# A change to a kernel

A Trainium2 kernel in Tile. Each change is traced through the code before it is run; then its result is given, and at the end why.

## The inputs

From the reference program:

~~~python
D_MODEL = 1024
BATCH = 1
SEQ = 256
DEPTH = 2
N_MEM = 256
EPS = 1e-6
A_WIDTH = D_MODEL // 2
A_CONV = 3
B_HEADS = 8
B_HEAD_DIM = D_MODEL // (2 * B_HEADS)
DILATED_PATTERN = ((128, 1), (512, 4), (2048, 16))
C_HEADS = 8
C_HEAD_DIM = D_MODEL // C_HEADS
C_CONV = 4
C_CHUNK = 64
X_HEADS = 4
X_HEAD_DIM = 64
D_FF = 2816
N_EXPERTS = 8
TOP_K = 2
D_FF_EXPERT = D_FF // 2
N_EVEN = (DEPTH + 1) // 2
N_ODD = DEPTH // 2
N_META = 16
BLOCK = 128
D_INNER = 2 * D_MODEL
SSD_HEAD_DIM = 64
SSD_HEADS = D_INNER // SSD_HEAD_DIM
SSD_GROUPS = 8
SSD_HEADS_PER_GROUP = SSD_HEADS // SSD_GROUPS
SSD_STATE = 128
CONV_WIDTH = 4
CONV_DIM = D_INNER + 2 * SSD_GROUPS * SSD_STATE
ATTN_HEAD_DIM = 64
ATTN_Q_HEADS = D_MODEL // ATTN_HEAD_DIM
ATTN_KV_HEADS = ATTN_Q_HEADS // 4
ATTN_REP = ATTN_Q_HEADS // ATTN_KV_HEADS
D_ATTN = ATTN_Q_HEADS * ATTN_HEAD_DIM
D_KV = ATTN_KV_HEADS * ATTN_HEAD_DIM
WINDOW = 128
ROPE_THETA = 10000.0
N_BRANCH = 2
D_FF_2 = 4 * D_MODEL
def setup_inputs(seed=0):
    out = dict(first_inputs(seed))
    for name, value in second_inputs(seed + 1).items():
        if name != "x":
            out[name + "_2"] = value
    return out
def setup_inputs(seed=0):
    import zlib
    import numpy as np
    out = dict(_drawn_inputs(seed))
    spreads = {}
    factors = {'norm_xattn': 8.0,
     'ev_k_norm': 2.894,
     'xa_q_norm': 2.935,
     'norm1_g_2': 3.955,
     'b_gate_2': 8.0,
     'conv_b_2': 8.0,
     'd_skip_2': 64.0,
     'ssd_norm_g_2': 5.996,
     'q_norm_g_2': 8.0,
     'k_norm_g_2': 8.0,
     'sinks_2': 26.243,
     'norm2_g_2': 2.953}
    for name, (base, spread) in spreads.items():
        noise = np.random.default_rng([zlib.crc32(name.encode()), seed]).standard_normal(out[name].shape)
        drawn = base * np.exp(spread * noise) if base else spread * noise
        out[name] = jnp.asarray(drawn.astype(out[name].dtype))
    for name, factor in factors.items():
        out[name] = (out[name] * factor).astype(out[name].dtype)
    return out
~~~

## The kernel

This version passes the check below. Parts that the changes do not touch are left out, as marked.

~~~python
import numpy as np
import concourse.bass as bass
from concourse import mybir
F32 = mybir.dt.float32
F32R = mybir.dt.float32r
AF = mybir.ActivationFunctionType
ALU = mybir.AluOpType
AX = mybir.AxisListType
P = 128
D = 1024
T1 = 256
META = 16
T2 = 272
EPS = 1e-6
BIG = 1e30
WCOLS = 2048
COMMON = {
    "acc": (T2, 1), "sq": (T2, 2), "hn": (T2, 2), "rb": (T2, 1), "hsq": (T2, 2), "cv": (T2, 2), "sth": (T2, 2),
    "W": (512, 2), "rsv": (72, 3), "rtok": (4, 2), "hst": (24, 4), "den": (16, 2), "am": (16, 6), "gain2": (1, 4),
    "xt": (2 * T2, 24),
}
RINGS_A = {
# ... lines 23 to 25 left out
RINGS_B = {
# ... lines 27 to 30 left out
RINGS_C = {
# ... lines 32 to 40 left out
C_SCALE = 128 ** -0.5
B1 = [(0, 128), (128, 128)]
B2 = [(0, 16), (16, 128), (144, 128)]
BV = [(0, 72), (72, 72), (144, 128)]
def _tiles(w, cols, c):
    k = w.shape[0]
    w = w[:, cols]
    n = w.shape[1]
    return np.ascontiguousarray(
        w.reshape(k // P, P, n // c, c).transpose(2, 1, 0, 3).reshape(n // c, P, (k // P) * c))
def _ktiles(w, kk):
    k, n = w.shape
    return np.ascontiguousarray(
        w.reshape(k // P // kk, kk, P, n).transpose(0, 2, 1, 3).reshape(k // P // kk, P, kk * n))
def _half(w, parts):
    return np.stack([_tiles(b, np.arange(w.shape[1]), P) for b in np.split(w, parts, axis=0)])
def _fm(x):
    t, d = x.shape
    return np.ascontiguousarray(x.reshape(t, d // P, P).transpose(2, 1, 0))
def _col(v):
    return np.ascontiguousarray(v.reshape(-1, P).T)
def _rep(v):
    return np.tile(v[None, :], (P, 1))
def _two(v):
    return np.tile(v, 2)[:, None]
class Pack:
    def __init__(self):
        self.parts, self.off, self.n = [], {}, 0
    def add(self, name, a):
        a = np.asarray(a, np.float32).reshape(P, -1)
        self.off[name] = (self.n, a.shape[1])
        self.n += a.shape[1]
        self.parts.append(a)
    def array(self):
        return np.ascontiguousarray(np.concatenate(self.parts, axis=1))
def consts():
# ... lines 77 to 92 left out
    p.add("iota", np.tile(i[None, :], (P, 1)))
    e = np.arange(8)
    p.add("before", np.tile((e[None, :] < e[:, None]).reshape(1, 64), (P, 1)))
# ... lines 96 to 98 left out
    t = np.arange(T2)
    half = 32
    freq = (np.float32(10000.0) ** (-np.arange(half, dtype=np.float32) / np.float32(half))).astype(np.float32)
    ang = (t.astype(np.float32)[:, None] * freq[None, :]).astype(np.float32)
    cos, sin = np.cos(ang).astype(np.float32), np.sin(ang).astype(np.float32)
# ... lines 104 to 109 left out
    p.amask = np.concatenate([add[16:144, :144], add[144:, :], np.tile(add[:16, :16], (8, 1))], axis=1)
    return p
def prep(x):
# ... lines 113 to 131 left out
    a["od_in"] = _tiles(w, np.concatenate([al(P) + P * (2 * i + u) + s for i in range(4) for s in (0, 1024, 2048) for u in range(2)]), 256)
    a["od_gate"] = _tiles(w, 3072 + al(1024), 256)
    a["od_out"] = _ktiles(x["od_w_out"][0], 2)
    a["router"] = _tiles(x["moe_router"][0], al(8), 8)
    gu = np.concatenate([al(256) + 256 * m + o for m in range(5) for o in (0, 1408)] + [al(1280, 1408), al(2688, 2816)])
    a["moe_gu"] = np.stack([_tiles(w, gu, 256) for w in x["moe_w_gu"][0]])
    wd = x["moe_w_down"][0]
    a["moe_down"] = np.stack([_ktiles(w[:1280], 2) for w in wd])
    a["moe_last"] = np.stack([_ktiles(w[1280:], 1) for w in wd])
    a["meta"] = _fm(x["meta_tokens_2"])
    heads = np.array([[4 * (2 * j) + r, 4 * (2 * j + 1) + r] for j in range(2) for r in range(4)]).reshape(-1)
    hcol = (heads[:, None] * 64 + al(64)[None, :]).reshape(-1)
    for l in range(2):
        w = x["w_in_2"][l]
        zo, xo, do, qo = 0, 2048, 6144, 6176
        ko, vo, go = qo + 1024, qo + 1280, qo + 1536
        a[f"k{l}"] = _tiles(w, ko + al(256), 256)
        a[f"v{l}"] = _tiles(w, vo + al(256), 256)
        a[f"q{l}"] = _tiles(w, qo + hcol, 256)
        a[f"dt{l}"] = _tiles(w, do + al(32), 32)
        a[f"ssd{l}"] = _tiles(w, np.concatenate([np.concatenate([
            xo + 256 * g + al(256), xo + 2048 + 128 * g + al(P), xo + 3072 + 128 * g + al(P), zo + 256 * g + al(256)])
            for g in range(8)]), 256)
        a[f"gs{l}"] = _tiles(w, go + al(1024), 256)
        a[f"ga{l}"] = _tiles(w, go + 1024 + al(1024), 256)
        a[f"sd{l}"] = _tiles(x["w_ssd_down_2"][l], al(D), P)
        a[f"ad{l}"] = _tiles(x["w_attn_down_2"][l][hcol], al(D), 256)
        a[f"wo{l}"] = _tiles(x["w_o_2"][l], al(D), 256)
        a[f"up{l}"] = _tiles(x["w_mlp_up_2"][l], al(4096), 256)
        a[f"down{l}"] = _half(x["w_mlp_down_2"][l], 2)
    s = Pack()
    for l in range(2):
        s.add(f"norm1{l}", _col(x["norm1_g_2"][l]))
        s.add(f"norm2{l}", _col(x["norm2_g_2"][l]))
        s.add(f"bgs{l}", _col(x["b_gate_2"][l][:1024]))
        s.add(f"bga{l}", _col(x["b_gate_2"][l][1024:]))
        s.add(f"conv{l}", x["conv_w_2"][l].reshape(4, 32, P).transpose(2, 1, 0))
        s.add(f"convb{l}", _col(x["conv_b_2"][l]))
        s.add(f"dtb{l}", _rep(x["dt_bias_2"][l]))
        s.add(f"alog{l}", _rep(x["a_log_2"][l]))
        s.add(f"dskip{l}", _col(np.repeat(x["d_skip_2"][l], 64)))
        s.add(f"sg{l}", _col(x["ssd_norm_g_2"][l]))
        s.add(f"qg{l}", _two(x["q_norm_g_2"][l]))
        s.add(f"kg{l}", _two(x["k_norm_g_2"][l]))
        s.add(f"sink{l}", _rep(x["sinks_2"][l][heads]))
    for l in range(2):
        for n in ("norm_mix", "norm_xattn", "norm_mem", "norm_ffn"):
            s.add(f"{n}{l}", _col(x[n][l]))
        s.add(f"xqg{l}", _two(x["xa_q_norm"][l]))
        s.add(f"xkg{l}", _two(x["xa_k_norm"][l]))
    s.add("evqg", _two(x["ev_q_norm"][0]))
    s.add("evkg", _two(x["ev_k_norm"][0]))
    s.add("evconv", x["ev_conv"][0].reshape(3, 4, P).transpose(2, 1, 0))
    s.add("odconv", x["od_conv"][0].reshape(4, 24, P).transpose(2, 1, 0))
    s.add("odalog", _rep(x["od_a_log"][0]))
    s.add("oddtb", _rep(x["od_dt_bias"][0]))
    s.add("odog", x["od_o_norm"][0][:, None])
    a["small"] = s.array()
    c = consts()
    a["consts"] = c.array()
    a["l0cnt"], a["l0add"] = c.l0
    a["level"], a["rope"], a["amask"] = c.level, np.ascontiguousarray(c.rope), np.ascontiguousarray(c.amask)
    return a, s.off, c.off
class Net:
    def __init__(self, tc, A, soff, coff, ctx, first):
        self.tc, self.nc, self.A = tc, tc.nc, A
        nc = self.nc
        pool = lambda name, bufs, **k: ctx.enter_context(tc.tile_pool(name=name, bufs=bufs, **k))
        self.const = pool("const", 1)
        self.wraw = pool("wraw", 4)
        self.whi = pool("whi", 4)
        self.wlo = pool("wlo", 4)
        self.psA = pool("psA", 4, space=bass.MemoryType.PSUM)
        self.psB = pool("psB", 4, space=bass.MemoryType.PSUM)
        nc.scalar.add_instruction(mybir.InstLoadActFuncSet(
            name=nc.get_next_instruction_name(), act_func_set_id=0, ins=[], outs=[]))
        self.uid, self.loads, self.rings, self.early = 0, 0, {}, None
        self.h = self.const.tile([P, 8, T2], F32, name="h")
        self.small = self.const.tile([P, A["small"].shape[1]], F32, name="small")
        self.cst = self.const.tile([P, A["consts"].shape[1]], F32, name="cst")
        nc.sync.dma_start(self.h[:, :4, META:], A["x"][:, :4])
        nc.sync.dma_start(self.small, A["small"])
        nc.sync.dma_start(self.h[:, 4:, META:], A["x"][:, 4:])
        self.first = self.load(first, 8)
        nc.sync.dma_start(self.cst, A["consts"])
        self.soff, self.coff = soff, coff
        self.ident, self.ones, self.triu = self.C("ident"), self.C("ones"), self.C("triu")
        self.nhalf = self.const.tile([P, 64], F32, name="nhalf")
        nc.gpsimd.memset(self.nhalf, -0.5)
        self.use(COMMON, pool("common", 1))
    def use(self, rings, pool):
        for tag, (words, bufs) in rings.items():
            self.rings[tag] = (pool, words, bufs)
    def C(self, name):
        o, n = self.coff[name]
        return self.cst[:, o:o + n]
    def S(self, name):
        o, n = self.soff[name]
        return self.small[:, o:o + n]
    def wt(self, shape, tag):
        pool, words, bufs = self.rings[tag]
        self.uid += 1
        t = pool.tile([P, words], F32, name=f"{tag}_{self.uid}", tag=tag, bufs=bufs)
        n = int(np.prod(shape[1:]))
        v = t[:shape[0], :n]
        if len(shape) == 3:
            v = v.rearrange("p (a b) -> p a b", b=shape[2])
        elif len(shape) == 4:
            v = v.rearrange("p (a b c) -> p a b c", b=shape[2], c=shape[3])
        return v
    def xt(self, tag="xt"):
        pool, words, bufs = self.rings[tag]
        self.uid += 1
        return pool.tile([P, 2, T2], F32R, name=f"{tag}_{self.uid}", tag=tag, bufs=bufs)
    def mm(self):
        self.uid += 1
        return self.psA.tile([P, 512], F32, name=f"mm_{self.uid}", tag="mm")
    def sm(self):
        self.uid += 1
        return self.psB.tile([P, 512], F32, name=f"sm_{self.uid}", tag="sm")
    def load(self, ap, kt):
        n = ap.shape[-1]
        c = n // kt
        self.uid += 1
        out = []
        step = kt if n <= WCOLS // 2 else (kt + 1) // 2
        for k0 in range(0, kt, step):
            m = min(kt - k0, step) * c
            self.loads += 1
            if "raw2" in self.rings and self.loads % 2 == 0:
                raw = self.wt([P, m], "raw2")
            else:
                raw = self.wraw.tile([P, WCOLS // 2], F32, name=f"raw_{self.uid}_{k0}", tag="raw")[:, :m]
            self.nc.sync.dma_start(raw, ap[:, k0 * c:k0 * c + m])
            out.append((m // c, c, raw))
        return out
    def weights(self, ap, kt):
        nc = self.nc
        out = []
        for t, c, raw in ap if isinstance(ap, list) else self.load(ap, kt):
            self.uid += 1
            hi = self.whi.tile([P, WCOLS // 2], F32R, name=f"whi_{self.uid}", tag="whi")
            lo = self.wlo.tile([P, WCOLS // 2], F32R, name=f"wlo_{self.uid}", tag="wlo")
            nc.scalar.activation(hi[:, :t * c], raw, AF.Copy)
            nc.vector.tensor_tensor(out=lo[:, :t * c], in0=raw, in1=hi[:, :t * c], op=ALU.subtract)
            out += [(hi[:, i * c:i * c + c], lo[:, i * c:i * c + c]) for i in range(t)]
        return out
    def mm3(self, out, wh, wl, x, t0, t1, start, stop):
        mm = self.nc.tensor.matmul
        mm(out, wh, x[:, 0, t0:t1], start=start, stop=False)
        mm(out, wh, x[:, 1, t0:t1], start=False, stop=False)
        mm(out, wl, x[:, 0, t0:t1], start=False, stop=stop)
    def linear(self, *a, **k):
        for _ in self.steps(*a, **k):
            pass
    def finish(self, steps):
        for _ in steps:
            pass
    def product(self, wk, cols, X, t0, t1):
        ps = [self.mm()[:w, :t1 - t0] for s, w in cols]
        for k, (wh, wl) in enumerate(wk):
            for p, (s, w) in zip(ps, cols):
                self.mm3(p, wh[:, s:s + w], wl[:, s:s + w], X[k], t0, t1, k == 0, k == len(wk) - 1)
        return ps
    def ahead(self, ap, t0, t1):
        def mid(X):
            wk = self.weights(ap, len(X))
            self.early = self.product(wk, [(s, P) for s in range(0, wk[0][0].shape[1], P)], X, t0, t1)
        return mid
    def steps(self, aps, X, t0, t1, evac, m0=0, fresh=False):
        m = m0
        for ap in aps:
            if self.early:
                groups, wk = [None], None
            else:
                wk = self.weights(ap, len(X))
                cols = [(s, min(P, wk[0][0].shape[1] - s)) for s in range(0, wk[0][0].shape[1], P)]
                groups = [cols] if fresh else [[c] for c in cols]
            for cols in groups:
                ps, self.early = self.early or self.product(wk, cols, X, t0, t1), None
                for p in ps:
                    evac(m, p)
                    m += 1
                    yield
            fresh = False
    def linear_tok(self, aps, X, blocks, evac):
        mm = self.nc.tensor.matmul
        kt = len(X)
        for j, ap in enumerate(aps):
            wk = self.weights(ap, kt)
            c = wk[0][0].shape[1]
            for b, (o, n) in enumerate(blocks):
                ps = self.mm()[:n, :c]
                for k, (wh, wl) in enumerate(wk):
                    xh, xl = X[k][:, 0, o:o + n], X[k][:, 1, o:o + n]
                    mm(ps, xh, wh, start=k == 0, stop=False)
                    mm(ps, xl, wh, start=False, stop=False)
                    mm(ps, xh, wl, start=False, stop=k == kt - 1)
                evac(j, b, ps)
    def split(self, dst, src, scale=None):
        nc = self.nc
        if scale is None:
            nc.scalar.activation(dst[:, 0], src, AF.Copy)
            nc.vector.tensor_tensor(out=dst[:, 1], in0=src, in1=dst[:, 0], op=ALU.subtract)
        else:
            nc.scalar.activation(dst[:, 0], src, AF.Copy, scale=scale)
            nc.vector.scalar_tensor_tensor(out=dst[:, 1], in0=src, scalar=scale, in1=dst[:, 0],
                                           op0=ALU.mult, op1=ALU.subtract)
    def rsqrt(self, out, in_, scale, n, eps=EPS):
        nc = self.nc
        V = nc.vector
        t = self.wt([P, 3, n], "rsv")
        v, a, y = (t[:, i, :] for i in range(3))
        V.tensor_scalar(out=v, in0=in_, scalar1=scale, scalar2=eps, op0=ALU.mult, op1=ALU.add)
        if n <= 8:
            nc.gpsimd.tensor_tensor(out=out, in0=v, in1=self.nhalf[:, :n], op=ALU.pow)
            return
        I32 = mybir.dt.int32
        V.tensor_scalar(out=y.bitcast(I32), in0=v.bitcast(I32), scalar1=1, scalar2=None, op0=ALU.logical_shift_right)
        V.tensor_scalar(out=y.bitcast(I32), in0=y.bitcast(I32), scalar1=-1.0, scalar2=float(0x5f3759df),
                        op0=ALU.mult, op1=ALU.add)
        for i in range(3):
            V.scalar_tensor_tensor(out=a, in0=y, scalar=-0.5, in1=y, op0=ALU.mult, op1=ALU.mult)
            V.tensor_tensor(out=a, in0=a, in1=v, op=ALU.mult)
            V.scalar_tensor_tensor(out=out if i == 2 else y, in0=a, scalar=1.5, in1=y, op0=ALU.add, op1=ALU.mult)
    def rms(self, src, gain, T, blocks, pre, both=None, rb=None, mid=None):
        nc = self.nc
        X = [self.xt() for _ in range(8)]
        if pre is None:
            ss = [self.sm()[:, :1] for _ in blocks]
            for k in range(8):
                self.split(X[k][:, :, :T], src[k], gain[:, k:k + 1])
                sq = self.wt([P, T2], "sq")[:, :T]
                nc.scalar.activation(sq, src[k], AF.Square)
                for p, (o, n) in zip(ss, blocks):
                    nc.tensor.matmul(p, sq[:, o:o + P], self.ones[:, 0:1], start=k == 0, stop=k == 7)
            r = self.wt([P, 4], "rtok")
            for b, p in enumerate(ss):
                self.rsqrt(r[:, b:b + 1], p, 1.0 / D, 1)
            return X, None, r
        acc = self.wt([P, T2], "acc")[:, :T]
        if not pre:
            for k in range(8):
                self.split(X[k][:, :, :T], src[k], gain[:, k:k + 1])
        sq0 = None
        for k in range(8):
            sq = self.wt([P, T2], "sq")[:, :T]
            nc.scalar.activation(sq, src[k], AF.Square)
            if k == 0:
                sq0 = sq
            else:
                nc.gpsimd.tensor_tensor(out=acc, in0=sq, in1=sq0 if k == 1 else acc, op=ALU.add)
        if mid is not None:
            mid(X)
        cols = blocks + (both or [])
        ss = self.sm()
        for b, (o, n) in enumerate(cols):
            nc.tensor.matmul(ss[:, b:b + 1], acc[:, o:o + P], self.ones[:, 0:1], start=True, stop=True)
        r = self.wt([P, 4], "rtok")
        self.rsqrt(r[:, :len(cols)], ss[:, :len(cols)], 1.0 / D, len(cols))
        bc = self.sm()[:, :T]
        for b, (o, n) in enumerate(blocks):
            nc.tensor.matmul(bc[:, o:o + n], r[:n, b:b + 1].to_broadcast((n, P)), self.ident[:n, :n],
                             start=True, stop=True)
        if rb is not None:
            nc.scalar.activation(rb, bc, AF.Copy)
        if pre or both is not None:
            Xn = X if both is None else [self.xt() for _ in range(8)]
            for k in range(8):
                hn = self.wt([P, T2], "hn")[:, :T]
                nc.vector.scalar_tensor_tensor(out=hn, in0=src[k], scalar=gain[:, k:k + 1], in1=bc,
                                               op0=ALU.mult, op1=ALU.mult)
                self.split(Xn[k][:, :, :T], hn)
            return X, None if both is None else Xn, r
        rb = self.wt([P, T2], "rb")[:, :T]
        nc.scalar.activation(rb, bc, AF.Copy)
        return X, rb, r
    def head_stats(self, sqs, blocks, scale, row=None):
        nc = self.nc
        nh, nb = 2 * len(sqs), len(blocks)
        ps = self.sm()
        for j, sq in enumerate(sqs):
# ... lines 414 to 417 left out
        r3 = r.rearrange("p (b h) -> p b h", b=nb)
        if row is None:
            self.rsqrt(r, ps[:, :nb * nh], scale, nb * nh)
            return r3
        V = nc.vector
# ... lines 423 to 429 left out
    def head_bcast(self, r, j, blocks):
        nc = self.nc
        ps = self.sm()
        nb = len(blocks)
        w = self.wt([P, nb, P], "W")
        nc.vector.tensor_copy(w.rearrange("p b (a d) -> p b a d", a=2),
                              r[:, :, 2 * j:2 * j + 2].unsqueeze(3).to_broadcast((P, nb, 2, 64)))
        for b, (o, n) in enumerate(blocks):
            nc.tensor.matmul(ps[:, o:o + n], w[:n, b], self.ident[:n, :n], start=True, stop=True)
        return ps[:, :blocks[-1][0] + P]
    def gain2(self, a, b):
        g = self.wt([P, 1], "gain2")
        self.nc.vector.tensor_tensor(out=g, in0=self.S(a), in1=self.S(b), op=ALU.mult)
        return g
    def transpose(self, out, in_):
        k = in_.shape[0]
        self.nc.tensor.transpose(out, in_, self.ident[:k, :k])
    def copy(self, i, out, in_):
        if i % 2:
            self.nc.vector.tensor_copy(out, in_)
        else:
            self.nc.scalar.activation(out, in_, AF.Copy)
    def hv(self, t0=META):
        return [self.h[:, k, t0:] for k in range(8)]
    def residual(self, t0=META):
        def evac(m, ps):
            self.nc.vector.tensor_tensor(out=self.h[:, m, t0:], in0=self.h[:, m, t0:], in1=ps, op=ALU.add)
        return evac
    def attend_out(self, pts, V, ps, h):
        for i, (pt, v) in enumerate(zip(pts, V)):
            self.nc.tensor.matmul(ps, pt, v, start=i == 0, stop=i == len(pts) - 1)
    def even_mixer(self):
        nc, A = self.nc, self.A
        X, rb, r = self.rms(self.hv(), self.S("norm_mix0"), T1, B1, pre=False, mid=self.ahead(self.first, 0, T1))
        r2 = self.wt([P, T1], "tA")
        nc.vector.tensor_tensor(out=r2, in0=rb, in1=rb, op=ALU.mult)
        q, k = ([self.wt([P, T1], "L") for _ in range(4)] for _ in range(2))
        sqs = []
        def qk(m, ps):
            dst = (q if m < 4 else k)[m % 4]
            nc.scalar.activation(dst, ps, AF.Copy)
            s = self.wt([P, T1], "hsq")
            nc.scalar.activation(s, ps, AF.Square)
            sqs.append(s)
# ... lines 474 to 480 left out
        cnt, add = (self.wt([P, 2, 256], "KV") for _ in range(2))
        nc.sync.dma_start(cnt.rearrange("p a b -> p (a b)"), A["l0cnt"])
        nc.sync.dma_start(add.rearrange("p a b -> p (a b)"), A["l0add"])
        for j in range(4):
            bc = self.head_bcast(rk, j, B1)
            nc.vector.scalar_tensor_tensor(out=k[j], in0=k[j], scalar=gg, in1=bc, op0=ALU.mult, op1=ALU.mult)
        V = [self.wt([P, 512], "KV") for _ in range(2)]
        def vev(j, b, ps):
            nc.scalar.activation(V[b][:, 256 * j:256 * j + 256], ps, AF.Copy, scale=r[:, b:b + 1])
        self.linear_tok([A["ev_v"][i] for i in range(2)], X, B1, vev)
        Y = [self.xt() for _ in range(8)]
# ... lines 492 to 551 left out
    def cross_kv(self, l):
        nc, A = self.nc, self.A
        mem = []
        for i in range(2):
            t = self.wraw.tile([P, WCOLS // 2], F32, name=f"mem{l}{i}", tag="raw").rearrange("p (k t) -> p k t", k=4)
            nc.sync.dma_start(t, A["mem"][:, 4 * i:4 * i + 4, :])
            mem += [t[:, k, :] for k in range(4)]
        X, _, _ = self.rms(mem, self.S(f"norm_mem{l}"), T1, B1, pre=True)
        if l:
            k = [self.keep.tile([P, 2, T2], F32R, name=f"xk1{j}") for j in range(2)]
            v = self.keep.tile([P, 2, T1], F32, name="xv1")
# ... lines 563 to 566 left out
        def kev(m, ps):
            nc.scalar.activation(raw[m], ps, AF.Copy)
            s = self.wt([P, T1], "hsq")
            nc.scalar.activation(s, ps, AF.Square)
            sqs.append(s)
# ... lines 572 to 580 left out
    def cross(self, l, kv):
        nc, A = self.nc, self.A
        k, v = kv
        X, _, r = self.rms(self.hv(), self.S(f"norm_xattn{l}"), T1, B1, pre=None)
        q = [self.xt() for _ in range(2)]
        sqs = []
        def qev(m, ps):
            s = self.wt([P, T1], "hsq")
            nc.scalar.activation(s, ps, AF.Square)
            sqs.append(s)
            self.split(q[m][:, :, :T1], ps)
# ... lines 592 to 594 left out
        Y = [self.xt() for _ in range(2)]
        for b in range(2):
            for j in range(2):
                o = self.wt([P, P], "oa")
                first = None
                for u in range(2):
                    h, lo = 2 * j + u, 64 * u
# ... lines 602 to 613 left out
                    tp = self.sm()
                    first = tp if first is None else first
                    for c in range(2):
                        self.transpose(tp[:, c * P:c * P + P], pr[:, c * P:c * P + P])
# ... lines 618 to 623 left out
                    nc.vector.tensor_scalar(out=o[:, lo:lo + 64], in0=tp[:, 256:320], scalar1=m[:, 2:3], scalar2=None,
                                            op0=ALU.mult)
                self.transpose(first[:, :P], o)
                self.split(Y[j][:, :, b * P:b * P + P], first[:, :P])
        self.linear([A[f"xo{l}"][0]], Y, 0, T1, self.residual())
    def swiglu(self):
        nc, A = self.nc, self.A
        X, rb, _ = self.rms(self.hv(), self.S("norm_ffn0"), T1, B1, pre=False, mid=self.ahead(A["ff_gu"][0], 0, T1))
        st = {}
        hid = {}
        def gu(i, ps):
# ... lines 635 to 643 left out
            else:
# ... lines 645 to 647 left out
                self.split(hid[m][:, :, :T1], a)
        for half in range(2):
            self.linear([A["ff_gu"][i] for i in range(11 * half, 11 * half + 11)], X, 0, T1, gu, m0=22 * half)
            self.linear([A["ff_down"][half][m] for m in range(8)], [hid[11 * half + k] for k in range(11)], 0, T1,
                        self.residual())
    def softplus(self, out, x, n):
        nc = self.nc
        V = nc.vector
# ... lines 656 to 669 left out
    def conv(self, ps, w, n, bias=None):
        nc = self.nc
        c = self.wt([P, T2], "cv")[:, :n]
        if bias is None:
            nc.scalar.activation(c, ps, AF.Copy, scale=w[:, 3:4])
        else:
            nc.scalar.activation(c, ps, AF.Identity, scale=w[:, 3:4], bias=bias)
        for j in (1, 2, 3):
            nc.vector.scalar_tensor_tensor(out=c[:, j:], in0=ps[:, :n - j], scalar=w[:, 3 - j:4 - j], in1=c[:, j:],
                                           op0=ALU.mult, op1=ALU.add)
        return c
    def silu2(self, out, x):
        nc = self.nc
        th = self.wt([P, T2], "sth")[:, :x.shape[1]]
        nc.scalar.activation(th, x, AF.Tanh, scale=0.5)
        nc.vector.scalar_tensor_tensor(out=out, in0=th, scalar=1.0, in1=x, op0=ALU.add, op1=ALU.mult)
    def delta_mixer(self):
        nc, A = self.nc, self.A
        V, G, mm = nc.vector, nc.gpsimd, nc.tensor.matmul
        rb = self.wt([P, T2], "rb")[:, :T1]
        Xu, X, r = self.rms(self.hv(), self.S("norm_mix1"), T1, B1, pre=False, both=[], rb=rb,
                           mid=self.ahead(A["od_gate"][0], 0, T1))
        gates = [None] * 8
        def gate(m, ps):
            gates[m] = self.wt([P, T1], "L")
            if m < 4:
                x = self.wt([P, T1], "yv")
                V.tensor_tensor(out=x, in0=ps, in1=rb, op=ALU.mult)
                ps = x
            self.silu2(gates[m], ps)
# ... lines 700 to 730 left out
        lt = self.wt([P, 7, P], "lv")
        nc.sync.dma_start(lt.rearrange("p s i -> p (s i)"), A["level"])
        lv = [lt[:, i, :] for i in range(7)]
        Y = [self.xt() for _ in range(8)]
        st, heads = {}, {}
        blk = lambda b: slice(b * P, b * P + P)
        def pair(i):
            T = [[st[(2 * i + u, n)] for n in range(3)] for u in range(2)]
# ... lines 739 to 781 left out
            NT = self.wt([P, 4, P], "B")
# ... lines 783 to 797 left out
            for s in range(1, 7):
# ... lines 799 to 816 left out
                yield
            two = [slice(2 * u, 2 * u + 2) for u in range(2)]
            return [(2 * i + u, T[u], x[:, t, :], at[:, t, :], c[:, t], vs[:, t], kds[:, u:u + 1], rq2[:, t])
                    for u, t in enumerate(two)]
        def head(h, T, X, at, c, vs, kds, rq2):
            q, k, v = T
# ... lines 823 to 861 left out
            heads[h] = on
            if gates[h] is not None:
                finish(h)
            yield
        def finish(h):
            to = self.sm()[:, :256]
            for b in range(2):
                self.transpose(to[:, blk(b)], heads[h][:, b, :])
            yv = self.wt([P, T1], "yv")
            V.scalar_tensor_tensor(out=yv, in0=to, scalar=og, in1=gates[h], op0=ALU.mult, op1=ALU.mult)
            self.split(Y[h][:, :, :T1], yv)
        def inev(j, ps):
            i, kind, u = j // 6, j % 6 // 2, j % 2
            t = self.wt([P, T1], "L")
            self.silu2(t, self.conv(ps, cw[:, 8 * kind + 2 * i + u, :], T1))
            st[(2 * i + u, kind)] = t
        ahead = []
        for i in range(4):
            self.linear([A["od_in"][j] for j in range(3 * i, 3 * i + 3)], X, 0, T1, inev, m0=6 * i)
            steps = pair(i)
            while True:
                try:
                    next(steps)
                except StopIteration as e:
                    done = e.value
                    break
                for a in ahead:
                    next(a, None)
            ahead = [head(*a) for a in done]
        self.linear([A["od_gate"][i] for i in range(2, 4)], X, 0, T1, gate, m0=4)
        for _ in range(5):
            for a in ahead:
                next(a)
        for h in range(4, 8):
# ... lines 896 to 901 left out
        for i in range(4):
            wk = self.weights(A["od_out"][i], 2)
            for m in range(8):
                ps = acc[m // 2][:, m % 2 * 256:m % 2 * 256 + 256]
                for u, (wh, wl) in enumerate(wk):
                    s = slice(m * P, m * P + P)
                    self.mm3(ps, wh[:, s], wl[:, s], Y[2 * i + u], 0, T1, False, i + u == 4 and m % 2 == 1)
                if i == 3 and m % 2:
                    V.tensor_tensor(out=self.h[:, m - 1:m + 1, META:], in0=self.h[:, m - 1:m + 1, META:],
                                    in1=acc[m // 2].rearrange("p (m t) -> p m t", m=2), op=ALU.add)
    def route(self):
        nc, A = self.nc, self.A
        V = nc.vector
        X, _, rtok = self.rms(self.hv(), self.S("norm_ffn1"), T1, B1, pre=None)
# ... lines 916 to 923 left out
        U = [[self.xt("xe") for _ in range(4)] for _ in range(2)]
# ... lines 925 to 935 left out
        before = self.C("before").rearrange("p (a b) -> p a b", a=8).unsqueeze(1).to_broadcast(four)
# ... lines 937 to 957 left out
        G = self.places(pos)
# ... lines 959 to 973 left out
        self.most = self.const.tile([P, 1], mybir.dt.int32, name="most")
# ... lines 975 to 980 left out
    def places(self, pos):
        G = [[self.wt([P, 4, P], "KV").bitcast(F32R) for _ in range(2)] for _ in range(2)]
        for e in range(8):
            for b in range(2):
                self.nc.vector.tensor_scalar(out=G[b][e // 4][:, e % 4, :], in0=self.C("iota"),
                                             scalar1=pos[:, b, e:e + 1], scalar2=None, op0=ALU.is_equal)
        return G
    def moe_round(self, U, pos, rc, G, first):
        nc, A = self.nc, self.A
        V, mm = nc.vector, nc.tensor.matmul
        if first:
            p2 = self.wt([P, 2, 8], "rt")
            V.tensor_scalar(out=p2, in0=pos, scalar1=-float(first), scalar2=None, op0=ALU.add)
            G = self.places(p2)
        for pr in range(4):
# ... lines 996 to 1011 left out
            for i in range(2):
# ... lines 1013 to 1023 left out
                def hidden(n, gate, up):
                    t, a = self.wt([P, n], "sth"), self.wt([P, n], "cv")
                    nc.scalar.activation(t, gate, AF.Tanh, scale=s2[:, 0:1])
                    V.scalar_tensor_tensor(out=t, in0=t, scalar=1.0, in1=gate, op0=ALU.add, op1=ALU.mult)
                    V.scalar_tensor_tensor(out=a, in0=up, scalar=s2[:, 1:2], in1=t, op0=ALU.mult, op1=ALU.mult)
                    yield
                    tp = self.sm()[:, :n]
                    for o in range(0, n, P):
                        self.transpose(tp[:, o:o + P], a[:, o:o + P])
                    at = self.wt([P, 2, n], "act").bitcast(F32R)
                    self.split(at, tp)
                    act.extend(at[:, :, o:o + P] for o in range(0, n, P))
                gate, late = None, iter(())
                for j in range(11):
                    wk = self.weights(A["moe_gu"][e, j], 8)
                    ps = self.mm()[:, :256]
                    for k, (wh, wl) in enumerate(wk):
                        xh, xl = (xg[k][:, q, i * P:i * P + P] for q in range(2))
                        mm(ps, xh, wh, start=k == 0, stop=False)
                        mm(ps, xl, wh, start=False, stop=False)
                        mm(ps, xh, wl, start=False, stop=k == 7)
                    if j == 10 or j % 2:
                        self.finish(late)
                        late = hidden(P, ps[:, :P], ps[:, P:]) if j == 10 else hidden(256, gate, ps)
# ... lines 1048 to 1051 left out
                for c in range(6):
                    if c == 2:
                        self.finish(late)
                    wk = self.weights(A["moe_down"][e, c] if c < 5 else A["moe_last"][e, 0], 2 if c < 5 else 1)
                    for d, (wh, wl) in enumerate(wk):
                        f = 2 * c + d
                        for n in range(2):
# ... lines 1059 to 1073 left out
    def rope(self, t, out):
        nc = self.nc
        ps = self.sm()[:, :T2]
        nc.tensor.matmul(ps, self.C("swap"), t, start=True, stop=True)
        a = self.wt([P, T2], "tB")
        nc.vector.tensor_tensor(out=a, in0=ps, in1=self.ropes[:, 1, :], op=ALU.mult)
        nc.gpsimd.tensor_tensor(out=t, in0=t, in1=self.ropes[:, 0, :], op=ALU.mult)
        nc.vector.tensor_tensor(out=out, in0=t, in1=a, op=ALU.add)
    def second_start(self):
        nc, A = self.nc, self.A
        self.ropes = self.wt([P, 2, T2], "KV")
        nc.sync.dma_start(self.ropes.rearrange("p a b -> p (a b)"), A["rope"])
        self.amask = self.wt([P, 144 + T2 + 16], "mask")
        nc.sync.dma_start(self.amask, A["amask"])
        fr = self.wt([P, 2 * P + 80], "fr").bitcast(F32R)
        self.identr, self.upaddr = fr[:, :P], fr[:, P:2 * P]
        self.onesr, self.hsel, self.nsel = fr[:64, 256:272], fr[:64, 272:304], fr[:64, 304:336]
        for t, s, c in ((self.identr, self.ident, 1.0), (self.upaddr, self.C("upadd"), 1.0),
                        (self.onesr, self.ones[:64, :16], 1.0), (self.hsel, self.C("hsel")[:64], 1.0),
                        (self.nsel, self.C("hsel")[:64], -1.0)):
            nc.scalar.activation(t, s, AF.Copy, scale=c)
    def attention(self, l, Xu, X, r, t0, Y):
        nc, A = self.nc, self.A
# ... lines 1097 to 1099 left out
        def kev(m, ps):
            t = self.wt([P, T2], "tA")
            nc.scalar.activation(t, ps, AF.Copy)
            raw.append(t)
            s = self.wt([P, T2], "hsq")
            nc.scalar.activation(s, ps, AF.Square)
            sqs.append(s)
# ... lines 1107 to 1115 left out
        def vev(j, b, ps):
            if b:
                V.tensor_scalar(out=vt[b], in0=ps, scalar1=vcol[b], scalar2=None, op0=ALU.mult)
            else:
                nc.scalar.activation(vt[b], ps, AF.Copy, scale=vcol[b])
# ... lines 1121 to 1124 left out
        def qev(m, ps):
            t = self.wt([P, T2], "tA")
            nc.scalar.activation(t, ps, AF.Copy, scale=self.S(f"qg{l}"))
            s = self.wt([P, T2], "hsq")
            nc.scalar.activation(s, ps, AF.Square)
            sqs.append(s)
            if m == 0:
                two = self.xt("xe").bitcast(F32)
                qall.extend(two[:, u, :] for u in range(2))
            self.rope(t, qall[len(qall) - 2 + m])
        def queries(i):
            sqs.clear()
            yield from self.steps([A[f"q{l}"][i]], X if i > 1 else Xu, 0, T2, qev)
            rq = self.head_stats(sqs, B2, 1.0 / 64, None if i > 1 else r)
            V.tensor_scalar(out=rq, in0=rq, scalar1=-0.125, scalar2=None, op0=ALU.mult)
            rqall.append(rq)
# ... lines 1141 to 1143 left out
        for jp in range(2):
            qt, rqs = qall[4 * jp:4 * jp + 4], rqall[2 * jp:2 * jp + 2]
            for b in (1, 2):
# ... lines 1147 to 1149 left out
                for j in range(4):
                    den, mx, es = (self.wt([P, 2], "am") for _ in range(3))
                    o = self.wt([P, P], "oa")
                    first = None
                    for u in range(2):
                        i, lo = 2 * j + u, 64 * u
# ... lines 1156 to 1162 left out
                        tp = self.sm()
                        first = tp if first is None else first
                        for c in range(b + 1):
                            k0, w = BV[c]
                            self.transpose(tp[:w, c * P:c * P + P], s[:, k0:k0 + w])
                        pT = self.wt([P, 384], "W")
                        self.copy(i, pT[:72, :256], tp[:72, :256])
# ... lines 1170 to 1182 left out
                        if u == 0:
                            yield
                    self.transpose(first[:, :P], o)
                    self.split(Y[4 * jp + j][:, :, q0:q0 + P], first[:, :P])
                    yield
                    if not jp and (b, j) in ((1, 2), (2, 1)):
                        yield from queries(2 + (b == 2))
            if not t0:
                self.meta_queries(l, jp, qt, kt, rqs, va, Y)
    def attention_out(self, l, Y, ag, t0):
        A, V = self.A, self.nc.vector
        def aev(m, ps):
            a = ag[m][:, t0:]
            V.scalar_tensor_tensor(out=a, in0=a, scalar=1.0, in1=ps, op0=ALU.add, op1=ALU.mult)
        self.linear([A[f"ad{l}"][c] for c in range(4)], Y, t0, T2, aev)
# ... lines 1198 to 1242 left out
    def ssd_start(self, l, X, t0):
        nc, A = self.nc, self.A
# ... lines 1245 to 1282 left out
        E0 = None
        if not t0:
            bd = self.wt([64, 32, META], "W").bitcast(F32R)
            V.tensor_tensor(out=bd, in0=pos[:, :META].unsqueeze(1).to_broadcast((64, 32, META)),
# ... lines 1287 to 1296 left out
    def ssd_decay(self, g, pos):
        mm = self.nc.tensor.matmul
        E = self.wt([P, 2, 512], "E")
# ... lines 1300 to 1313 left out
    def ssd_group(self, l, g, st, E, xs, B, C, sz, t0, Y):
# ... lines 1315 to 1319 left out
        D_, SG = self.S(f"dskip{l}"), cw[:, 160:]
        hs = slice(4 * g, 4 * g + 4)
        M = META
# ... lines 1323 to 1332 left out
        S = [self.wt([P, 256], "yv") for _ in range(2)]
        nc.scalar.activation(S[0], sp[:, :256], AF.Copy)
        if not t0:
            x0 = self.wt([P, 256], "tB")[:M]
            V.tensor_tensor(out=h4(x0), in0=h4(tp[:M, :256]), in1=b4(dt[:M, 0, hs], M, 64), op=ALU.mult)
# ... lines 1338 to 1391 left out
        for i in range(2):
            D1 = D_[:, 2 * g + i:2 * g + i + 1]
            if not t0:
                V.scalar_tensor_tensor(out=xs[i][:, :M], in0=xs[i][:, :M], scalar=D1,
                                       in1=tp[:, 416 + i * M:416 + i * M + M], op0=ALU.mult, op1=ALU.add)
            V.scalar_tensor_tensor(out=xs[i][:, M:], in0=xs[i][:, M:], scalar=D1, in1=yT[:, 256 * i:256 * i + 256],
                                   op0=ALU.mult, op1=ALU.add)
        sq = []
        for i in range(2):
            V.tensor_tensor(out=sz[i][:, t0:], in0=xs[i][:, t0:], in1=sz[i][:, t0:], op=ALU.mult)
            sq.append(self.wt([P, T2], "sq"))
            nc.scalar.activation(sq[i][:, t0:], sz[i][:, t0:], AF.Square, scale=0.5)
        V.tensor_tensor(out=sq[0][:, t0:], in0=sq[0][:, t0:], in1=sq[1][:, t0:], op=ALU.add)
        yield
        ss = self.sm()
        blocks = list(enumerate(B2))[1 if t0 else 0:]
        for b, (o, n) in blocks:
            mm(ss[:, b:b + 1], sq[0][:, o:o + P], self.ones[:, 0:1], start=True, stop=True)
        r = self.wt([P, 4], "gp")
        b0 = blocks[0][0]
        self.rsqrt(r[:, b0:3], ss[:, b0:3], 1.0 / 256, 3 - b0)
        yield
        bc = self.sm()[:, :T2]
        for b, (o, n) in blocks:
            mm(bc[:, o:o + n], r[:n, b:b + 1].to_broadcast((n, P)), self.ident[:n, :n], start=True, stop=True)
        for i in range(2):
            yn = self.wt([P, T2], "hn")
            V.scalar_tensor_tensor(out=yn[:, t0:], in0=sz[i][:, t0:], scalar=SG[:, 2 * g + i:2 * g + i + 1],
                                   in1=bc[:, t0:], op0=ALU.mult, op1=ALU.mult)
            self.split(Y[2 * g + i][:, :, t0:], yn[:, t0:])
    def mixers(self, l, Xu, X, r, t0):
        nc, A = self.nc, self.A
        V = nc.vector
        Ya = [self.xt() for _ in range(8)]
        att = self.attention(l, Xu, X, r, t0, Ya)
        next(att)
        st = self.ssd_start(l, X, t0)
        cw = st[5]
        for _ in range(4):
            next(att)
        Ys = []
        chain = iter(())
        for g in range(8):
            xs, bcs, sz = [], [], []
            def ev(i, ps):
                t = self.wt([P, T2], "L")
                if i < 4:
                    m = (2 * g + i) if i < 2 else (16 + g if i == 2 else 24 + g)
                    c = self.conv(ps, cw[:, 4 * m:4 * m + 4], T2, bias=cw[:, 128 + m:129 + m])
                    th = self.wt([P, T2], "sth")
                    nc.scalar.activation(th, c, AF.Tanh)
                    V.scalar_tensor_tensor(out=t, in0=th, scalar=1.0, in1=c, op0=ALU.add, op1=ALU.mult)
                    (xs if i < 2 else bcs).append(t)
                else:
                    self.silu2(t[:, t0:], ps)
                    sz.append(t)
            E = self.ssd_decay(g, st[4])
            for part in (self.steps([A[f"ssd{l}"][3 * g + c] for c in range(2)], X, 0, T2, ev),
                         self.steps([A[f"ssd{l}"][3 * g + 2]], X, t0, T2, ev, m0=4)):
                for _ in part:
                    next(chain, None)
                    next(att, None)
            for _ in chain:
                next(att, None)
            Ys += [self.xt("xe" if g < 2 or g > 5 else "xt") for _ in range(2)]
            chain = self.ssd_group(l, g, st, E, xs, bcs[0], bcs[1], sz, t0, Ys)
        ag = []
        def gev(m, ps):
            ag.append(self.wt([P, T2], "L"))
            nc.scalar.activation(ag[m][:, t0:], ps, AF.Tanh, scale=0.5, bias=self.hb[1][:, m:m + 1])
        for _ in self.steps([A[f"ga{l}"][c] for c in range(4)], X, t0, T2, gev):
            next(chain, None)
            next(att, None)
        for _ in chain:
            pass
        for _ in att:
            pass
        return Ya, Ys, ag
    def second_layer(self, l):
        nc, A = self.nc, self.A
        V = nc.vector
        t0 = META if l == 1 else 0
        Xu, X, r = self.rms(self.hv(0), self.S(f"norm1{l}"), T2, B2, pre=False, both=[BV[1]],
                           mid=self.ahead(self.first if self.two and not l else A[f"k{l}"][0], 0, T2))
        hb = self.wt([P, 16], "ms")
        V.tensor_scalar(out=hb[:, :8], in0=self.S(f"bgs{l}"), scalar1=0.5, scalar2=None, op0=ALU.mult)
        V.tensor_scalar(out=hb[:, 8:], in0=self.S(f"bga{l}"), scalar1=0.5, scalar2=None, op0=ALU.mult)
        self.hb = (hb[:, :8], hb[:, 8:])
        Ya, Ys, ag = self.mixers(l, Xu, X, r, t0)
        self.attention_out(l, Ya, ag, t0)
        st, mg = {}, []
        def gev(m, ps):
            th = self.wt([P, T2], "sth")
            nc.scalar.activation(th[:, t0:], ps, AF.Tanh, scale=0.5, bias=self.hb[0][:, m:m + 1])
            st[m] = th
        def sev(m, ps):
            a = self.wt([P, T2], "hn")
            V.scalar_tensor_tensor(out=a[:, t0:], in0=st[m][:, t0:], scalar=1.0, in1=ps, op0=ALU.add, op1=ALU.mult)
            V.tensor_tensor(out=a[:, t0:], in0=a[:, t0:], in1=ag[m][:, t0:], op=ALU.add)
            x = self.xt()
            self.split(x[:, :, t0:], a[:, t0:], scale=0.5)
            mg.append(x)
        for c in range(4):
            self.linear([A[f"gs{l}"][c]], X, t0, T2, gev, m0=2 * c)
            self.linear([A[f"sd{l}"][2 * c + i] for i in range(2)], Ys, t0, T2, sev, m0=2 * c)
        self.linear([A[f"wo{l}"][i] for i in range(4)], mg, t0, T2, self.residual(t0))
        if l == 0 and self.stop == "h1_0" or l == 1 and self.stop == "h1_1":
            return
        T = T2 - t0
        X, rb, _ = self.rms(self.hv(t0), self.S(f"norm2{l}"), T, B1 if t0 else B2, pre=False,
                        mid=self.ahead(A[f"up{l}"][0], 0, T))
        r2 = self.wt([P, T2], "acc")[:, :T]
        V.tensor_tensor(out=r2, in0=rb, in1=rb, op=ALU.mult)
        hid = {}
        def up(m, ps):
            a = self.wt([P, T2], "tA")[:, :T]
            nc.scalar.activation(a, ps, AF.Relu)
            b = self.wt([P, T2], "tB")[:, :T]
            V.tensor_tensor(out=b, in0=a, in1=a, op=ALU.mult)
            hid[m] = self.xt("xe" if m % 16 > 7 else "xt")
            self.split(hid[m][:, :, :T], b)
        def dn(m, ps):
            a = self.wt([P, T2], "cv")[:, :T]
            V.tensor_tensor(out=a, in0=ps, in1=r2, op=ALU.mult)
            V.tensor_tensor(out=self.h[:, m, t0:], in0=self.h[:, m, t0:], in1=a, op=ALU.add)
        for half in range(2):
            self.linear([A[f"up{l}"][i] for i in range(8 * half, 8 * half + 8)], X, 0, T, up, m0=16 * half)
            self.linear([A[f"down{l}"][half][m] for m in range(8)], [hid[16 * half + k] for k in range(16)], 0, T, dn)
def body(tc, A, outs, soff, coff, stop=None):
    from contextlib import ExitStack
    with ExitStack() as ctx:
        two = stop is not None and stop.startswith("h")
        n = Net(tc, A, soff, coff, ctx, A["k0" if two else "ev_qk"][0])
        n.stop, n.two = stop, two
        def done(name, t0=META):
            if stop == name:
                tc.nc.sync.dma_start(outs, n.h[:, :, t0:])
            return stop == name
        if not two:
            with tc.tile_pool(name="keep", bufs=1) as n.keep:
                with tc.tile_pool(name="wka", bufs=1) as wk:
                    n.use(RINGS_A, wk)
                    n.even_mixer()
                    if done("mix0"):
                        return
                    kv0 = n.cross_kv(0)
                    n.cross(0, kv0)
                    if done("xa0"):
                        return
                    kv1 = n.cross_kv(1)
                    n.swiglu()
                    if done("ffn0"):
                        return
                with tc.tile_pool(name="wkb", bufs=1) as wk:
                    n.use(RINGS_B, wk)
                    n.delta_mixer()
                    if done("mix1"):
                        return
                with tc.tile_pool(name="wkc", bufs=1) as wk:
                    n.use(RINGS_C, wk)
                    n.cross(1, kv1)
                    if done("xa1"):
                        return
                    r = n.route()
                    n.moe_round(*r, 0)
                    most = tc.nc.values_load(n.most[0:1, 0:1], min_val=0, max_val=256)
                    with tc.If(most > P):
                        n.moe_round(*r, P)
                    n.rings.pop("raw2")
                    if done("ffn1"):
                        return
        with tc.tile_pool(name="wk2", bufs=1) as wk:
            n.use(RINGS2, wk)
            tc.nc.sync.dma_start(n.h[:, :, :META], A["meta"])
            n.second_start()
            for l in range(2):
                n.second_layer(l)
                if done(f"h1_{l}", 0) or done(f"h2_{l}", 0):
                    return
        tc.nc.sync.dma_start(outs, n.h[:, :, META:])
def kernel(**inputs):
    import concourse.bacc as _bacc
    import concourse.tile as _tile
    from concourse.bass_utils import run_bass_kernel_spmd as _run
    arrays, soff, coff = prep({k: np.asarray(v) for k, v in inputs.items()})
    nc = _bacc.Bacc("TRN2", target_bir_lowering=False, num_devices=1)
    A = {k: nc.dram_tensor(f"in_{k}_dram", v.shape, mybir.dt.from_np(v.dtype), kind="ExternalInput").ap()
         for k, v in arrays.items()}
    out = nc.dram_tensor("out_0_dram", (P, 8, T1), F32, kind="ExternalOutput").ap()
    with _tile.TileContext(nc) as tc:
        body(tc, A, out, soff, coff)
    r = _run(nc, [{f"in_{k}_dram": v for k, v in arrays.items()}], core_ids=[0])
    y = r.results[0]["out_0_dram"]
    return np.ascontiguousarray(y.transpose(2, 1, 0).reshape(1, T1, D))
~~~

## The check

Each version is built for the chip and then run in the instruction-level simulator with its race detector on. The run must end, and the outputs must be finite and agree with the reference within bounds. A version can fail by a data race, a semaphore race, a deadlock, NaN or inf, wrong values, a read of memory that it has not written, or a refusal by the build. The simulator fills memory that was never written with NaN and refuses most reads of bytes that still belong to an earlier tile. Tile gives a tile its slot at its first write; tiles of one tag take their slots in the order in which the code first writes them, while other ready work may be reordered; a deadlock over slots is found when the kernel is built.

## Change 1, to the kernel above

~~~diff
--- before.py
+++ after.py
@@ -209,10 +209,10 @@
         self.h = self.const.tile([P, 8, T2], F32, name="h")
         self.small = self.const.tile([P, A["small"].shape[1]], F32, name="small")
         self.cst = self.const.tile([P, A["consts"].shape[1]], F32, name="cst")
+        nc.sync.dma_start(self.small, A["small"])
         nc.sync.dma_start(self.h[:, :4, META:], A["x"][:, :4])
-        nc.sync.dma_start(self.small, A["small"])
+        self.first = self.load(first, 8)
         nc.sync.dma_start(self.h[:, 4:, META:], A["x"][:, 4:])
-        self.first = self.load(first, 8)
         nc.sync.dma_start(self.cst, A["consts"])
         self.soff, self.coff = soff, coff
         self.ident, self.ones, self.triu = self.C("ident"), self.C("ones"), self.C("triu")
@@ -293,9 +293,9 @@
             for p, (s, w) in zip(ps, cols):
                 self.mm3(p, wh[:, s:s + w], wl[:, s:s + w], X[k], t0, t1, k == 0, k == len(wk) - 1)
         return ps
-    def ahead(self, ap, t0, t1):
+    def ahead(self, ap, t0, t1, wk=None):
+        wk = wk or self.weights(ap, 8)
         def mid(X):
-            wk = self.weights(ap, len(X))
             self.early = self.product(wk, [(s, P) for s in range(0, wk[0][0].shape[1], P)], X, t0, t1)
         return mid
     def steps(self, aps, X, t0, t1, evac, m0=0, fresh=False):
@@ -1472,7 +1472,9 @@
         V = nc.vector
         t0 = META if l == 1 else 0
         Xu, X, r = self.rms(self.hv(0), self.S(f"norm1{l}"), T2, B2, pre=False, both=[BV[1]],
-                           mid=self.ahead(self.first if self.two and not l else A[f"k{l}"][0], 0, T2))
+                           mid=self.ahead(A[f"k{l}"][0], 0, T2, None if l else self.first))
+        if not l:
+            self.second_start()
         hb = self.wt([P, 16], "ms")
         V.tensor_scalar(out=hb[:, :8], in0=self.S(f"bgs{l}"), scalar1=0.5, scalar2=None, op0=ALU.mult)
         V.tensor_scalar(out=hb[:, 8:], in0=self.S(f"bga{l}"), scalar1=0.5, scalar2=None, op0=ALU.mult)
@@ -1554,6 +1556,7 @@
                         return
                     r = n.route()
                     n.moe_round(*r, 0)
+                    n.first = n.weights(A["k0"][0], 8)
                     most = tc.nc.values_load(n.most[0:1, 0:1], min_val=0, max_val=256)
                     with tc.If(most > P):
                         n.moe_round(*r, P)
@@ -1563,7 +1566,8 @@
         with tc.tile_pool(name="wk2", bufs=1) as wk:
             n.use(RINGS2, wk)
             tc.nc.sync.dma_start(n.h[:, :, :META], A["meta"])
-            n.second_start()
+            if two:
+                n.first = n.weights(n.first, 8)
             for l in range(2):
                 n.second_layer(l)
                 if done(f"h1_{l}", 0) or done(f"h2_{l}", 0):
~~~

### Trace

1. The hunks, in order.
- Hunk 1: reorders the opening DMAs to `small`, `h[:, :4]`, `load(first, 8)` (tag `raw`), `h[:, 4:]`, `cst`.
- Hunk 2: `ahead` calls `self.weights(ap, 8)` at its own call, before `rms`, or takes a ready `wk`; tags `raw`, `whi`, `wlo`.
- Hunk 3: `second_layer(0)` passes `self.first` as `wk`; `second_start` moves behind the first `rms`; tags `KV`, `mask`, `fr`.
- Hunk 4: `n.first = n.weights(A["k0"][0], 8)` is placed between `moe_round(*r, 0)` and `tc.If(most > P)`.
- Hunk 5: `second_start` leaves `body`; a `weights` call is added under `if two`.

2. Hunk 1. The five DMAs write disjoint tiles or disjoint halves of `h`, and Tile draws each reader's wait from the tile history. `load` reads `self.rings`, `self.loads` and `self.wraw`, all set above these lines. Nothing depends on the order.

3. Hunk 2, count. Is 8 equal to `len(X)`? `rms` has `X = [self.xt() for _ in range(8)]`, so yes. A tile of 256 columns gives n = 8·256 = 2048, above `WCOLS // 2` = 1024, so step = 4. Trips k0 = 0 and 4 each load m = 1024 words. One `weights` call therefore takes 2 `raw`, 2 `whi` and 2 `wlo` tiles, and each pool has 4 slots.

4. Hunk 2, lifetime. Does another `weights` call fall between the early split and `mid(X)`? `rms` contains none. The two hi/lo pairs are read by `product` inside that same `rms`, so they free in code order. In `even_mixer`, `self.first` is still the list from `load`, and `isinstance(ap, list)` takes it. The four callers with a DRAM tile behave alike.

5. Hunk 3. `kernel` calls `body` with stop = None, so two = False and hunk 5's call is dead. For l = 0, `wk` is hunk 4's list of 8 (hi, lo) views; `wk[0][0].shape[1]` = 256 gives two PSUM products, as before. For l = 1, `wk` is None and the split is fresh. `self.ropes` is first read in `rope`, reached from `mixers`, after the new call place. `rms` uses `self.ident` and `self.ones`, not the `fr` views. That order holds.

6. Hunk 4, who holds the slots. The call writes `whi` tiles a, b and `wlo` tiles a, b before the `If`. Their first readers are the matmuls of `mid(X)` in `second_layer(0)`, after the `If` block. The block is scheduled as one unit and does not interleave with outside work, so those 2 + 2 slots stay held through it. The second `moe_round` has 2 `whi` and 2 `wlo` slots, where it had 4. The block is built whatever value `most` takes at run time. The `raw` or `raw2` tiles of this load free after the subtract, before the block.

7. Can the gate/up loop run on two slots? j = 0: `weights(A["moe_gu"][e, j], 8)` has n = 2048, so 2 tiles; 24 matmuls read them into `ps`. j = 1 needs two more slots, released when j = 0's matmuls finish, and these stand earlier in the code. j = 10 likewise. The hi copy on ScalarE waits for its slot. PSUM `mm` has 4 slots; `gate` and `ps` are held until `hidden` runs, which comes at most one j later, so at most 4 are live. No cycle appears; only the prefetch is lost.

8. The down loop. c = 0..4: `_ktiles(w[:1280], 2)` gives n = 2·1024 = 2048, kt = 2, c = 1024, step = 1: two tiles. c = 5: n = 1024, kt = 1: one tile. Each `wk` is consumed by `for d, (wh, wl) in enumerate(wk)` before the next call, and `self.finish(late)` at c = 2 precedes that call. Demand never exceeds 2 in the printed lines. Lines 996–1011, 1013–1023, 1048–1051 and 1059–1073 are left out.

9. Could the held data be overwritten inside the block? Tile releases a tile only after all its accessors, and the accessors of a, b include the post-block matmuls. Under that rule the slots are not reassigned. The pools `whi` and `wlo` are opened on `ctx` and outlive `wkc`. If a slot were bound by a fixed rotation over 4, the third tile in the block would wait on a, a cycle; the description is allocation from the free pool at first write. On allocation across a conditional block the Trainium skill does not say.

10. Branch skipped or taken: the writes of a, b lie outside the block, so both paths reach `product` with written bytes. `U`, `pos` and `G` already cross this block in the same way, through other tags.

11. Weighing. No printed line gives a certain fault. The riskiest access is `product` reading a, b after the block. Its data is kept by release after the last accessor, and the slot demand is closed by the `step` line in `load`, two tiles per call against two free slots. The possible fault, ranked first, is a slot deadlock at build in `whi`/`wlo`. The version is expected to pass, narrowly.

Verdict before the run: it passes the check (chance of passing: 60 in 100).

### Result

The version deadlocked.

~~~text
DeadlockException: Deadlock detected!
Tile whi_2393_13889 (needed by I-13791, BassTileConditionalBlock from kernel.py::1561) is waiting for a slot of tag 'whi' of pool 'whi' (bufs=4); only 2 of that tag's slots are held (by whi_2363_13769, whi_2364_13773), but this control-flow block can't start until as many are free as its body uses.
If the tiles on a line above must be live at the same time, raise bufs= for their tag or give some of them another tag.
  line 1585, in kernel: with _tile.TileContext(nc) as tc:
~~~

## Trying a fix

The message says the block from line 1561, `with tc.If(most > P):`, cannot start until as many `whi` slots are free as its body uses; the tag has bufs=4 and `whi_2363_13769`, `whi_2364_13773` hold 2. These are the two `hi` tiles of `n.weights(A["k0"][0], 8)`, which hunk 4 put before the block: n = 2048, step = 4, two trips. Their readers, the matmuls of `mid(X)`, come after the block, so they cannot free before it. Step 7 took two free slots as enough for one call at a time, but the block cannot start until as many are free as its body uses. `wlo` has the same two tiles held, though the message does not name it. The split can start behind the block.

~~~diff
--- before.py
+++ after.py
@@ -1557,9 +1557,9 @@
                     r = n.route()
                     n.moe_round(*r, 0)
-                    n.first = n.weights(A["k0"][0], 8)
                     most = tc.nc.values_load(n.most[0:1, 0:1], min_val=0, max_val=256)
                     with tc.If(most > P):
                         n.moe_round(*r, P)
                     n.rings.pop("raw2")
+                    n.first = n.weights(A["k0"][0], 8)
                     if done("ffn1"):
                         return
~~~

No early `whi` or `wlo` tile is now live across the block, so all 4 slots of each can free for it. Behind the pop, the load takes `raw` tiles from `wraw`, which outlives `wkc`. The two pairs then wait only for the first `rms` of `second_layer(0)`, and no other `weights` call lies between. No space is added. The remaining risk is a fault that the build had not yet reached, such as the moved `second_start` against left-out lines. Chance of passing: 88 in 100.

The patched version passed the check.

The run confirms the cure, in the check only and not on a chip: no `whi` or `wlo` tile is held across the block. The message never named `wlo`, and no hunk was tested alone. "The same two tiles" is wrong for `wlo`: it held two `lo` tiles of its own from that call. The patch gives up starting this load and split before the `If`, and keeps both ahead of `rms`. "Their readers, the matmuls" is inexact: the subtract in `weights` reads `hi` first.

## Why change 1 failed

The deciding rule comes from the message: a control-flow block starts only when as many slots of a tag are free as its body uses. Before the change, `mid(X)` called `weights` for `A["k0"][0]` inside the `rms` of `second_layer(0)`, behind the block. Each earlier `whi` and `wlo` tile had its last reader before the block, so none was pinned at its entry.

On a chip. The build stops while the instructions are being ordered, so no program exists and nothing reaches a chip.

The trace in hindsight. Step 6 found the held tiles, then went wrong with "The second `moe_round` has 2 `whi` and 2 `wlo` slots". It assumed that a block needs its free slots only one at a time, as straight-line code does. Steps 7, 8 and 11 counted demand per `weights` call on that basis. Step 9 left the entry rule open, and step 11 ranked a slot deadlock first among the possible faults, yet the forecast chose a pass. The printed lines showed `moe_round` taking 11·2 + 5·2 + 1 = 33 `whi` tiles per expert inside a block scheduled as one unit, with half the slots pinned until after it.

Step 10's "already cross this block in the same way" is false: `U` and `pos` are arguments to the block's own `moe_round`, and `G` is rebuilt there. Step 7's "at most one j later" is not shown: in the printed lines, the `hidden` made at j = 1 is finished at j = 3, and lines 1048–1051, which may start it sooner, are left out. The count of 4 stands for the printed lines of the gate/up loop. Step 6's "Their first readers are the matmuls" is false for the `whi` tiles, which the subtract in `weights` reads first; the matmuls are their last readers, and these decide the release. Step 2's "five DMAs" counts `load` as one; for a tile of 256 columns it issues two.

To carry over. When tiles are first written before a control-flow block such as a `tc.If` and last used after it, as in a hoisted prefetch, check whether the body uses the same tag. Where the body does not itself use the tiles held, the block needs at entry as many free slots as its body uses, so compare `bufs` minus the tiles held across it with that demand, not with the demand of one call. The demand stops at `bufs`, however many tiles the body takes: the body takes 33 `whi` tiles per expert in the printed lines, and the versions that left all 4 slots free for it passed.
